# A change to a kernel

A Trainium2 kernel in raw Bass. Each change is traced through the code before it is run; then its result is given, and at the end why.

## The inputs

From the reference program:

~~~python
D_MODEL = 1024
BATCH = 1
SEQ = 512
DEPTH = 1
HEAD_DIM = 128
MIX_WIDTH = D_MODEL
GDN_WIDTH = MIX_WIDTH // 2
RET_WIDTH = MIX_WIDTH - GDN_WIDTH
GDN_HEADS = GDN_WIDTH // HEAD_DIM
RET_HEADS = RET_WIDTH // HEAD_DIM
SHORT_CONV = 4
FFN_CONV = 3
D_FF = ((8 * D_MODEL // 3 + 255) // 256) * 256
CHUNK = 64
RET_ROPE_BASE = 10000.0
EPS = 1e-6
IN_SPLITS = (GDN_WIDTH, GDN_WIDTH, GDN_WIDTH, GDN_WIDTH, GDN_HEADS, GDN_HEADS,
             RET_WIDTH, RET_WIDTH, RET_WIDTH, RET_WIDTH)
IN_COLS = 4 * GDN_WIDTH + 2 * GDN_HEADS + 4 * RET_WIDTH
DEPTH_2 = 2
N_MIXERS = 3
HEAD_DIM_2 = 64
BLOCK = 128
D_FF_2 = 4 * D_MODEL
A_HEADS = D_MODEL // HEAD_DIM_2
A_GROUPS = ((128, 1, 6), (512, 4, 5), (2048, 16, 5))
B_HEADS = D_MODEL // (2 * HEAD_DIM_2)
C_HEADS = D_MODEL // HEAD_DIM_2
C_KV_HEADS = 4
C_GROUP = C_HEADS // C_KV_HEADS
GRID_W = 64
ROPE_THETA = 10000.0
AXIS_ROPE_DIM = HEAD_DIM_2 // 2
NUM_BUCKETS = 32
REL_MAX_DISTANCE = 1024
REL_BIAS_HEADS = A_HEADS
def setup_inputs(seed=0):
    out = dict(first_inputs(seed))
    for name, value in second_inputs(seed + 1).items():
        if name != "x":
            out[name + "_2"] = value
    return out
def setup_inputs(seed=0):
    import zlib
    import numpy as np
    out = dict(_drawn_inputs(seed))
    spreads = {}
    factors = {'gdn_norm_w': 5.841,
     'mlp_norm_w': 3.957,
     'norm_mix_g_2': 4.802,
     'norm_final_g_2': 8.258,
     'b_lambda_2': 5.019,
     'b_subln_g_2': 45.772,
     'norm_mlp_g_2': 3.367}
    for name, (base, spread) in spreads.items():
        noise = np.random.default_rng([zlib.crc32(name.encode()), seed]).standard_normal(out[name].shape)
        drawn = base * np.exp(spread * noise) if base else spread * noise
        out[name] = __import__('jax').numpy.asarray(drawn.astype(out[name].dtype))
    for name, factor in factors.items():
        out[name] = (out[name] * factor).astype(out[name].dtype)
    return out
~~~

## The kernel

This version passes the check below. Parts that the changes do not touch are left out, as marked.

~~~python
import math
from contextlib import ExitStack
import numpy as np
import concourse.bass as bass
from concourse import mybir
F32 = mybir.dt.float32
F32R = mybir.dt.float32r
ALU = mybir.AluOpType
ACT = mybir.ActivationFunctionType
AX_X = mybir.AxisListType.X
P = 128
SEQ = 512
D = 1024
KD = D // P
TOK = SEQ // P
# ... lines 16 to 25 left out
HD = 64
BUCKETS = 32
DIFF_HEADS = 8
# ... lines 29 to 31 left out
GC = 256
UNIT = KD * GC
def t5_bucket(rel):
    half = BUCKETS // 2
# ... lines 36 to 67 left out
        at, n = CONST_AT[name]
# ... lines 69 to 98 left out
        for half, delta in enumerate(deltas):
# ... lines 100 to 123 left out
class Projection:
    units = 0
    groups = 0
    def __init__(self, weights, kt, upg, cols, step, iters):
        self.view = weights.rearrange("(k p) n -> p k n", p=P)
        self.kt, self.upg, self.cols, self.step, self.iters = kt, upg, cols, step, iters
# ... lines 130 to 134 left out
        self.norm = False
def build(nc, t, out):
# ... lines 137 to 142 left out
    def region(*specs):
        with ExitStack() as own:
            return [own.enter_context(nc.sbuf_tensor(n, s, d)) for n, s, d in specs]
    with ctx:
        hT = sb("hT", [P, KD, SEQ])
# ... lines 148 to 164 left out
        mean_head, mean_model = const("mean_head"), const("mean_model")
        eps = const("eps")
        def par_col(name, n=0):
            return par[:, PAR_AT[name] + n:PAR_AT[name] + n + 1]
# ... lines 169 to 174 stand in the diff
            ("g_A", [P, TOK, 4, P], F32), ("g_T", [P, TOK, 4, P], F32), ("g_rv", [P, TOK, 4, P], F32), ("g_rp", [P, TOK, SEQ], F32),
            ("proj", [P, 32, SEQ], F32), ("g_u", [P, 4, P], F32), ("g_S", [P, 4, P], F32), ("g_small", [P, 16, 16], F32))
        g_m, g_dT = (hT[:, 4 * i:4 * i + 4, :].rearrange("p c (h d) -> p c h d", h=4) for i in range(2))
        _, ab_raw, ab_both, ffn_rows, one_hot, rel_bias, bias_rows = region(
            ("early_behind", [P, (2 * KD + 24) * SEQ], F32), ("ab_raw", [P, KD, 8], F32), ("ab_both", [P, KD, 16], F32R), ("ffn_rows", [P, 2, P], F32), ("one_hot", [BUCKETS, RB_COLS], F32),
            ("rel_bias", [BUCKETS, HEADS], F32), ("bias_rows", [HEADS, RB_COLS], F32))
        a_vn, a_vc, a_vb, a_s, a_pT, a_fold, a_q, a_k, a_v, a_near, a_stat = region(
# ... lines 182 to 185 left out
        b_v, b_at, b_q, b_k, b_vT, b_bias, b_lam, b_small = region(
            ("b_v", [P, TOK, D], F32), ("b_at", [P, 2, TOK, SEQ], F32), ("b_q", [P, KD, SEQ], F32),
            ("b_k", [P, KD, SEQ], F32), ("b_vT", [P, KD, SEQ], F32), ("b_bias", [P, 2, 2, 896], F32), ("b_lam", [P, 4, HD], F32),
# ... lines 189 to 208 left out
        r_model, r_head = r_cols[:, 0:TOK], r_cols[:, TOK:TOK + 8 * TOK]
# ... lines 210 to 224 left out
        h_ready = sem("h_ready")
        norm_sq, norm_six, norm_two, norm_r, norm_hi, norm_lo = (
            sem(n) for n in ("norm_sq", "norm_six", "norm_two", "norm_r", "norm_hi", "norm_lo"))
# ... lines 228 to 232 left out
        def at(name):
            if name not in stages:
                stages[name] = sem(name)
            return stages[name]
# ... lines 237 to 248 left out
        p_q, p_k, p_v, p_o, p_in, p_dn = [], [], [], [], [], []
        for layer, (qkv, wo) in enumerate((("a_w_qkv_2", "a_w_o_2"), ("b_w_qkv_2", "b_w_o_2"))):
# ... lines 251 to 253 left out
            for half in range(2):
                f = half * D_FF2 // 2
                p_in.append(Projection(t["mlp_w_in_2"][layer], KD, 1, (f, f + GC), 2 * GC, 4))
                p_dn.append(Projection(t["mlp_w_out_2"][layer, f:f + D_FF2 // 2, :], KD, 2, (0, GC), 2 * GC, 2))
            phases += [p_q[-1], p_k[-1], p_v[-1], p_o[-1], p_in[-2], p_dn[-2], p_in[-1], p_dn[-1]]
        phases[-1].last = True
        residual_from = {1: p_out, 2: p_down[1], 4: p_o[0], 5: p_dn[1], 6: p_o[1], 7: p_dn[3]}
        for ph in residual_from.values():
            ph.norm = True
        IN_PLACE_BEFORE = {3: 0, 8: 8}
        LAST = 8
        N_UNITS = phases[-1].u0 + phases[-1].per * phases[-1].iters
# ... lines 266 to 272 stand in the diff
            BESIDE[2 + h, "late"] = [("ro", h)]
        def norm_ring(n):
            return [("norm", n), ("norm_b", n)]
        ring = []
        ring += [("x", f) for f in range(4)] + [("par",)] + [("x", f) for f in range(4, KD)]
        ring += norm_ring(0) + [("ffn0",), ("ab",)] + [("bias", n) for n in range(RB_COLS // SEQ)] + [("gc",)]
        ring += [("R", c) for c in range(TOK)]
        ring += [("l2", 0), ("l2", 1)] + [("l2_b", n) for n in range(8)]
        for name in ("gram", "qk"):
            ring += [(name, c) for c in range(TOK)]
        ring += [("rot", n) for n in range(4)]
        for name in ("rv", "A0"):
            ring += [(name, c) for c in range(TOK)]
        ring += [("rot", n) for n in range(4, 8)]
        for n in range(1, LEVELS):
            ring += [("P", n, c) for c in range(TOK)] + BESIDE.get(n, [])
            ring += [("Z", n, c) for c in range(TOK)] + BESIDE.get((n, "late"), [])
            if n < LEVELS - 1:
                ring += [("T", n, c) for c in range(TOK)]
        for c in range(TOK):
            ring += ([("ks", c)] if c else []) + [("u", c), ("o", c)] + ([("ds", c)] if c < TOK - 1 else [])
            if c == 1:
                ring += [("rms_b", n) for n in range(4, 8)]
            elif c == 2:
                ring += [("x_again", f) for f in range(4)]
        ring += [("rms", 0)] + [("rms_b", n) for n in range(4)] + [("x_again", f) for f in range(4, KD)]
        ring += norm_ring(1)
        ring += norm_ring(2) + norm_ring(3)
        ring += [("vn", c) for c in range(len(NEAR_CHUNKS))] + [("vc", c) for c in range(4)] + [("vb", c) for c in range(4)]
        for n in range(len(A_UNITS) + A_LAG):
            ring += [("s", n)] if n < len(A_UNITS) else []
            ring += [("pt", n - A_LAG)] if n >= A_LAG else []
        ring += [("z_tok",)] + [("zb", g) for g in range(3)]
        ring += norm_ring(4)
        ring += norm_ring(5)
        ring += [("bv", n) for n in range(2 * TOK)]
        for n in range(B_UNITS + B_LAG + 1):
            if n < B_UNITS:
# ... lines 311 to 330 stand in the diff
            i, before = ring_place[key]
            return bank[i], ring_free[i], before
        def ring_group(pe, key):
            b, free, before = ring_slot(key)
            if before:
                pe.wait_ge(free, before)
            return b
        def ring_filled(ins):
            ins.then_inc(ring_ready, 1)
        def ring_read(eng, key):
            b, free, before = ring_slot(key)
            eng.wait_ge(ring_ready, ring_at[key] + 1)
            return b
        def ring_done(eng, ins, key):
            b, free, before = ring_slot(key)
            ins.then_inc(free, 1)
            eng.wait_ge(free, before + 1)
        def ring_taken(eng, key):
            b, free, before = ring_slot(key)
            eng.wait_ge(free, before + 1)
# ... lines 351 to 359 left out
        def group_left(eng, ph, n):
            eng.wait_ge(bank_free, ph.g0 + n + 3)
        PARTS = ((0, 4), (4, 6), (6, 8))
        def residual_part(eng, n, part):
            if n == 0:
                ring_taken(eng, ("x", PARTS[part][1] - 1))
            elif n in IN_PLACE_BEFORE:
                eng.wait_ge(h_ready, IN_PLACE_BEFORE[n] + PARTS[part][1])
            else:
                group_left(eng, residual_from[n], part + 1)
        def done(eng, ins, what, value):
            ins.then_inc(what, 1)
            eng.wait_ge(what, value)
# ... lines 373 to 410 left out
        def _(sp):
            sp.dma_start(consts[:, 0:FIRST_CONSTS], t["consts"][:, 0:FIRST_CONSTS]).then_inc(consts_loaded, 16)
            for half in range(2):
                cols = slice(half * SEQ, (half + 1) * SEQ)
                sp.dma_start(x_rows[:, :, cols], t["x"][0].rearrange("(c p) d -> p c d", p=P)[:, :, cols]).then_inc(x_loaded[half], 16)
            for ph in phases:
                weight_loads(sp, ph)
            for n in range(8):
                half, c = divmod(n, TOK)
                ring_taken(sp, ("y", n))
                sp.dma_start(out[0, c * P:(c + 1) * P, half * SEQ:(half + 1) * SEQ],
                             x_rows[:, c, half * SEQ:(half + 1) * SEQ]).then_inc(stored, 16)
# ... lines 423 to 425 left out
        def mixer_pool(pool):
# ... lines 427 to 447 left out
            pool.dma_start(x_rows[:, :, :], t["x"][0].rearrange("(c p) d -> p c d", p=P)).then_inc(at("x_loaded_again"), 16)
# ... lines 449 to 512 left out
        def project(pe, ph, hi, lo, tiles_ready=None, norms=(), pairs_ready=None, order=range(KD), between=None):
            def three(j, g, tile, k, src, start, final):
                b = proj_bank[2 * g + tile]
                cols = slice(k * GC + tile * P, k * GC + tile * P + P)
                nc.tensor.matmul(b[:, :], w_hi[:, j % 2, cols], hi[src], start=start, stop=False)
                nc.tensor.matmul(b[:, :], w_hi[:, j % 2, cols], lo[src], start=False, stop=False)
                return nc.tensor.matmul(b[:, :], w_lo[:, j % 2, cols], hi[src], start=False, stop=final)
            def round_(it, by_tile):
                for g in range(2):
                    pe.wait_ge(bank_free, it * 2 + ph.g0 + g + 1)
                    for q in range(ph.upg):
# ... lines 524 to 533 left out
                        elif pairs_ready and g == 0:
# ... lines 535 to 549 left out
                        if by_tile and j < len(norms):
                            norm_tensor(pe, norms[j])
# ... lines 552 to 559 left out
            elif ph.iters > begin:
                with pe.Fori(begin, ph.iters) as it:
                    round_(it, False)
        def norm_tensor(pe, n):
            b = ring_group(pe, ("norm", n))
            pe.wait_ge(norm_six, n + 1)
            pe.wait_ge(norm_two, n + 1)
            for c in range(TOK):
                for f in (0, 6):
# ... lines 569 to 574 stand in the diff
            four_products(pe, key, lambda c: r[:, 4 * n + c:4 * n + c + 1].broadcast_to([P, P]), lambda c: ident)
        def head_sums(pe, key, squares, ready, tiles, weight):
            b = ring_group(pe, key)
            for k, n in enumerate(tiles):
                pe.wait_ge(ready, n + 1)
                for c in range(TOK):
                    ins = nc.tensor.matmul(b[:, 4 * k + c:4 * k + c + 1], squares(n)[:, c * P:(c + 1) * P], weight[:, 0:1],
                                           start=True, stop=True)
            ring_filled(ins)
        def four_transposes(pe, key, src):
            b = ring_group(pe, key)
            for i in range(4):
                ins = nc.tensor.transpose(b[:, i * P:(i + 1) * P], src(i), ident)
            ring_filled(ins)
        def four_products(pe, key, lhsT, rhs):
            b = ring_group(pe, key)
            for i in range(4):
                ins = nc.tensor.matmul(b[:, i * P:(i + 1) * P], lhsT(i), rhs(i), start=True, stop=True)
            ring_filled(ins)
        def decay_rows(pe):
            b = ring_group(pe, ("gc",))
# ... lines 596 to 598 left out
            ring_filled(nc.tensor.matmul(b[:, 16:32], ones, SMALL["g"], start=True, stop=True))
            for c in range(TOK):
                four_products(pe, ("R", c), lambda h: col("g", c, h).broadcast_to([P, P]), lambda h: upper)
        def unit_lengths(pe, half):
            head_sums(pe, ("l2", half), lambda n: sq4[:, n % 4, :], at("l2_sq"), range(4 * half, 4 * half + 4), ones)
        def length_rows(pe, half):
            pe.wait_ge(at("l2_r"), half + 1)
            for n in range(4 * half, 4 * half + 4):
                spread(pe, ("l2_b", n), r_head, n)
        def half_products(pe, key, n, lhsT, rhs):
            b = ring_group(pe, key)
# ... lines 610 to 612 left out
            ring_filled(ins)
        def grams(pe):
            ring_taken(pe, ("l2_b", 7))
# ... lines 616 to 620 left out
        def turn(pe, half):
            group_left(pe, p_ret[half], 1)
            for n in range(4 * half, 4 * half + 4):
                b = ring_group(pe, ("rot", n))
                ring_filled(nc.tensor.matmul(b[:, :], const("turn"), proj[:, 16 + n, :], start=True, stop=True))
# ... lines 626 to 738 left out
        def attention_a_tensor(pe):
            group_left(pe, p_v[0], 3)
            for group, (name, v) in enumerate((("vn", a_vn), ("vc", a_vc), ("vb", a_vb))):
                for c in range(v.shape[1]):
# ... lines 743 to 745 left out
                    ring_filled(ins)
            for n in range(len(A_UNITS) + A_LAG + 1):
                if n < len(A_UNITS):
                    group, h, _, _ = A_UNITS[n]
                    rows = a_rows(h)
                    b = ring_group(pe, ("s", n))
# ... lines 752 to 754 left out
                    ring_filled(ins)
                if A_LAG <= n < len(A_UNITS) + A_LAG:
                    m = n - A_LAG
                    pe.wait_ge(at("p_ready"), m + 1)
                    four_transposes(pe, ("pt", m), lambda i: a_s[:, m % 4, i * P:(i + 1) * P])
                if n > A_LAG:
                    weighted_values(pe, n - A_LAG - 1)
        def weighted_values(pe, n):
# ... lines 763 to 767 left out
            cols = (h - (0, 6, 10)[group]) * HD
            ring_taken(pe, (name, v.shape[1] - 1))
            ring_taken(pe, ("pt", n))
            for k, (i, c) in enumerate(a_parts(n)):
                o = queries(proj_bank[pair % 2][rows, :], group, i)
                pairs = group == 0
                ins = nc.tensor.matmul(o, v[:, c, cols:cols + HD], a_pT[:, n % 2, k * P:(k + 1) * P],
                                       start=not pairs or k % 2 == 0, stop=not pairs or k % 2 == 1)
            ins.then_inc(at("pv_ready"), 1)
            if n == len(A_UNITS) - 1:
                pe.wait_ge(at("z_ready_a"), 1)
                pe.wait_ge(at("fold_loaded"), 32)
                b = ring_group(pe, ("z_tok",))
                ring_filled(nc.tensor.matmul(b[:, 0:64], a_fold[:, :], a_stat[:, 216:280], start=True, stop=True))
# ... lines 782 to 784 left out
        def attention_b_tensor(pe):
            group_left(pe, p_v[1], 3)
            for n in range(2 * TOK):
                four_transposes(pe, ("bv", n), lambda i: b_vT[:, 4 * (n % 2) + i, (n // 2) * P:(n // 2 + 1) * P])
            for n in range(B_UNITS + B_LAG + 1):
                h, i = divmod(n, 4)
                if n < B_UNITS:
                    for j in range(2):
                        rows = slice(64 * j, 64 * j + 64)
                        b = ring_group(pe, ("bs", n, j))
                        ring_filled(nc.tensor.matmul(b[:, :], b_q[rows, h, i * P:(i + 1) * P], b_k[rows, h, :], start=True, stop=True))
                if B_LAG <= n < B_UNITS + B_LAG:
# ... lines 797 to 820 stand in the diff
            pe.wait_ge(consts_loaded, 16)
            for f in range(KD):
                pe.wait_ge(x_loaded[f // 4], 16)
                if f == 4:
                    pe.wait_ge(rows_loaded, 16 * len(PAR_ROWS))
                    b = ring_group(pe, ("par",))
                    ring_filled(nc.tensor.transpose(b[:, 0:PAR_N], par_rows[0:PAR_N, :], ident[0:PAR_N, 0:PAR_N]))
                four_transposes(pe, ("x", f), lambda c: x_rows[:, c, f * P:(f + 1) * P])
            project(pe, p_conv, N_HI, N_LO, (norm_lo, 0), (0,))
            pe.wait_ge(at("ffn_rows_loaded"), 32)
            b = ring_group(pe, ("ffn0",))
            nc.tensor.transpose(b[:, 0:P], ffn_rows[:, 0, :], ident)
            rest = FFN_CONV_ROWS - P
            ring_filled(nc.tensor.transpose(b[:, P:FFN_CONV_ROWS], ffn_rows[0:rest, 1, :], ident[0:rest, 0:rest]))
            pe.wait_ge(at("ab_lo"), 1)
            b = ring_group(pe, ("ab",))
            for c in range(TOK):
                for k in range(KD):
                    n = slice(c * P, (c + 1) * P)
# ... lines 840 to 842 left out
            ring_filled(ins)
            pe.wait_ge(at("bias_in"), 32)
            for n in range(RB_COLS // SEQ):
                b = ring_group(pe, ("bias", n))
                ring_filled(nc.tensor.matmul(b[0:HEADS, :], rel_bias[:, :], one_hot[:, n * SEQ:(n + 1) * SEQ], start=True, stop=True))
# ... lines 848 to 860 left out
                project(pe, p_down[half], FF_HI, FF_LO, pairs_ready=(ff_lo_ready, 1 + half * half_a // 2))
            layer_tensor(pe, 0, 2, attention_a_tensor)
# ... lines 863 to 873 stand in the diff
                act.wait_ge(w_used, it * per + v0 - 1)
            act.activation(w_hi[:, s, :], raw[:, s, :], ACT.Copy).then_inc(hi_ready, 1)
# ... lines 876 to 880 left out
        def rounds(eng, ph, mine, own_per, split, group, early=None, between=None):
# ... lines 882 to 892 left out
            loop = ph.iters - 1 if ph.norm else ph.iters
            if loop == 1:
                round_(0, True)
            elif loop:
# ... lines 897 to 913 left out
        def next_split(eng, n, split, j):
            ph = residual_from.get(n)
            if n == 0:
                split(eng, j, j)
# ... lines 918 to 924 stand in the diff
            name, w0 = {0: ("attn_norm", 0), 1: ("mlp_norm", 0), 4: ("mlp_g", 0), 5: ("mix_g", KD), 6: ("mlp_g", KD)}[n]
            return par_col(name, w0 + f)
        def squared(act, n, part):
            a, b = PARTS[part]
            done(act, act.activation(scratch[:, a:b, :], hT[:, a:b, :], ACT.Square), norm_sq, 3 * n + part + 1)
        def norm_scalar(act, n):
            ph = residual_from.get(n)
            if ph:
                own_splits(act, ph, split_hi)
            for part, (a, b) in enumerate(PARTS):
                if part == 1 and n:
                    next_split(act, n, split_hi, 0)
                residual_part(act, n, part)
                if n in SPLIT:
                    for f in range(a, b):
                        done(act, act.activation(n_hi[:, f, :], hT[:, f, :], ACT.Copy, scale=input_weight(n, f)),
                             norm_hi, KD * SPLIT[n] + f + 1)
                if n:
                    squared(act, n, part)
                elif part == 1:
                    next_split(act, n, split_hi, 0)
            if n == 0:
                for part in range(3):
                    squared(act, n, part)
            own_act(act, act.activation(act_mark[:, :], eps, ACT.Sqrt))
            next_split(act, n, split_hi, 1)
            b = ring_read(act, ("norm", n))
            ring_done(act, act.activation(r_model, b[:, 0:TOK], ACT.Sqrt, bias=eps), ("norm", n))
# ... lines 953 to 958 stand in the diff
                                                       ALU.mult, ALU.subtract), norm_lo, KD * SPLIT[n] + f + 1)
            if ph:
                own_splits(dve, ph, split_lo)
            low(*PARTS[0])
            if ph:
                residual_group(dve, ph, ph.iters - 1, 0)
            low(*PARTS[1])
# ... lines 966 to 968 left out
            low(*PARTS[2])
            dve.wait_ge(norm_sq, 3 * n + 3)
            done(dve, dve.tensor_tensor(scratch[:, 6, :], scratch[:, 6, :], scratch[:, 7, :], ALU.add), norm_two, n + 1)
# ... lines 972 to 977 stand in the diff
            else:
                ring_done(dve, dve.tensor_copy(rstd[:, :], b[:, :]), ("norm_b", n))
            if n in IN_PLACE:
                name, count = IN_PLACE[n]
                for f in range(KD):
                    done(dve, dve.scalar_tensor_tensor(hT[:, f, :], hT[:, f, :], par_col(name, f), rstd[:, :], ALU.mult, ALU.mult),
                         h_ready, count + f + 1)
# ... lines 985 to 987 left out
        def conv_gates_scalar(act):
# ... lines 989 to 995 left out
            own_act(act, act.activation(S["e"], S["e"], ACT.Exp, scale=-1.0))
            done(act, act.activation(S["l"], S["e"], ACT.Ln, bias=ones[:, 0:1]), at("ln_ready"), 1)
            done(act, act.activation(a_log_b, a_log_b, ACT.Exp), at("ealog_ready"), 1)
            done(act, act.activation(by_head(S["beta"]), ab[:, :, 4:8], ACT.Exp, scale=-1.0), at("exp_b"), 1)
        def decays_scalar(act):
            S = SMALL
            ring_taken(act, ("gc",))
            done(act, act.activation(S["eg"], S["gcum"], ACT.Exp), at("eg_ready"), 1)
            done(act, act.activation(S["cd"], S["glast"], ACT.Exp), at("cd_ready"), 1)
            for c in range(TOK):
                b = ring_read(act, ("R", c))
# ... lines 1007 to 1009 left out
            for c in range(TOK):
                ring_taken(act, ("R", c))
                for h in range(4):
                    act.activation(g_dT[:, c, h, :], g_dT[:, c, h, :], ACT.Exp, bias=col("neg_gcum", c, h))
                    ins = act.activation(g_m[:, c, h, :], g_m[:, c, h, :], ACT.Exp, bias=col("gcum", c, h), scale=-1.0)
                done(act, ins, at("decay_ready"), c + 1)
        def head_roots(act, key, n):
            b = ring_read(act, key)
            ring_done(act, act.activation(r_head[:, 4 * n:4 * n + 16], b[:, 0:16], ACT.Sqrt, bias=eps), key)
        def silu_gates(act, ph, tile, k):
            group_left(act, ph, 1)
            gates = proj[:, tile:tile + 4, :]
            done(act, act.activation(gates, gates, ACT.Silu), at("silu_gate"), k)
        def mixer_scalar(act):
            def take(key, dst):
                b = ring_read(act, key)
                ring_done(act, act.activation(dst, quad(b), ACT.Copy), key)
# ... lines 1027 to 1106 left out
        def mlp_scalar(act, layer):
            for half in range(2):
                n = 2 * layer + half
                def group(it, g):
# ... lines 1111 to 1113 left out
                    done(act, act.activation(ff_hi[:, bass.ds(it * 4 + 2 * g, 2), :], scratch[:, 2 * g:2 * g + 2, :], ACT.Copy),
                         at("sq_hi"), it * 2 + 8 * n + g + 1)
                rounds(act, p_in[n], a_own, 2, split_hi, group)
                rounds(act, p_dn[n], a_own, 0, split_hi, no_group)
        def attention_a_scalar(act):
            for name, v in (("vn", a_vn), ("vc", a_vc), ("vb", a_vb)):
                for c in range(v.shape[1]):
                    b = ring_read(act, (name, c))
                    ring_done(act, act.activation(v[:, c, :], b[:, 0:3 * P], ACT.Copy), (name, c))
            pairs = 0
            for n in range(len(A_UNITS) + A_LAG + 1):
# ... lines 1125 to 1136 left out
                if A_LAG <= n < len(A_UNITS) + A_LAG:
                    m = n - A_LAG
                    b = ring_read(act, ("pt", m))
                    if m >= 2:
                        act.wait_ge(at("pv_ready"), m - 1)
                    ring_done(act, act.activation(a_pT[:, m % 2, :], b[:, :], ACT.Copy), ("pt", m))
                if n > A_LAG:
                    m = n - A_LAG - 1
                    _, h, _, tiles = A_UNITS[m]
                    if h % 2 == 1 and tiles[-1] == 3:
                        act.wait_ge(at("pv_ready"), m + 1)
                        done(act, act.activation(a_q[:, h // 2, :], proj_bank[h // 2 % 2][:, :], ACT.Copy), at("pair_taken"), pairs + 1)
# ... lines 1149 to 1151 left out
            for n in range(KD):
                act.wait_ge(at("att_ready"), n + 1)
                done(act, act.activation(ATT_HI[n], a_q[:, n, :], ACT.Copy), at("att_hi"), n + 1)
        def attention_b_scalar(act):
            for n in range(2 * TOK):
                b = ring_read(act, ("bv", n))
                ring_done(act, act.activation(b_v[:, n // 2, (n % 2) * SEQ:(n % 2 + 1) * SEQ], b[:, :], ACT.Copy), ("bv", n))
# ... lines 1159 to 1165 stand in the diff
                    act.wait_ge(at("bm_neg"), n + 1)
                    for j in range(2):
                        e = b_s[:, n % 4, j, :]
# ... lines 1169 to 1171 left out
                if B_LAG <= n < B_UNITS + B_LAG:
                    h, i = divmod(n - B_LAG, 4)
                    b = ring_read(act, ("at", n - B_LAG))
# ... lines 1175 to 1182 stand in the diff
                if n == B_EARLY:
                    roots(0)
            roots(1)
            for n in range(KD):
                ring_taken(act, ("brms_b", n))
                done(act, act.activation(ATT_HI[n], b_q[:, n, :], ACT.Copy), at("att_hi"), KD + n + 1)
        @block.scalar
        def _(act):
            def rows(name, r0, n):
                return t[name].rearrange("a (r c) -> (a r) c", c=P)[r0:r0 + n, :]
            order = [("gdn_conv", t["gdn_conv_w"][0].rearrange("j (r c) -> (j r) c", c=P)),
                     ("attn_norm", rows("attn_norm_w", 0, KD)), ("mlp_norm", rows("mlp_norm_w", 0, KD)),
                     ("final_norm", t["final_norm_w"].rearrange("(r c) -> r c", c=P)),
                     ("mix_g", rows("norm_mix_g_2", 0, 2 * KD)), ("mlp_g", rows("norm_mlp_g_2", 0, 2 * KD)),
                     ("norm_final", t["norm_final_g_2"].rearrange("(r c) -> r c", c=P)),
# ... lines 1198 to 1202 left out
            ring_taken(act, ("par",))
            norm_scalar(act, 0)
            act.wait_ge(ab_loaded, 16 * 3)
            done(act, act.activation(ab_hi, ab_raw[:, :, :], ACT.Copy), at("ab_hi"), 1)
            def conv_last_tap(it, g):
                for tile in range(2):
# ... lines 1209 to 1211 left out
                    else:
                        group_left(act, p_conv, it * 2 + g)
                    w = par[:, bass.ds(it * 4 + PAR_AT["gdn_conv"] + 36 + n, 1)]
                    done(act, act.activation(proj[:, bass.ds(it * 4 + n, 1), :], taken[:, n, :].unsqueeze(1), ACT.Copy, scale=w),
# ... lines 1216 to 1238 left out
            norm_scalar(act, 5)
            layer_scalar(act, 1, attention_b_scalar)
# ... lines 1241 to 1250 stand in the diff
            def scaled(it, g):
                for tile in range(2):
# ... lines 1253 to 1278 left out
        def gate_inputs(dve):
            b = ring_read(dve, ("ab",))
            ring_done(dve, dve.tensor_reduce(ab, b[:, 0:64].rearrange("p (c w e) -> p c e w", w=2, e=8), AX_X, ALU.add), ("ab",))
            own_dve(dve, dve.tensor_tensor(ab, ab, r_model.unsqueeze(2).broadcast_to([P, TOK, 8]), ALU.mult))
# ... lines 1283 to 1293 left out
        def decays_vector(dve):
            S = SMALL
            b = ring_read(dve, ("gc",))
            ring_done(dve, dve.tensor_copy(g_small[:, 5:7, :].rearrange("p a c -> p (a c)"), b[:, 0:32]), ("gc",))
# ... lines 1298 to 1456 left out
        def layer_vector(dve, layer, attention):
# ... lines 1458 to 1461 left out
            def low(n):
                dve.wait_ge(at("att_hi"), KD * layer + n + 1)
                done(dve, dve.tensor_tensor(ATT_LO[n], q[:, n, :], ATT_HI[n].bitcast(F32), ALU.subtract),
                     at("att_lo"), KD * layer + n + 1)
            attention(dve, low)
            residual(dve, p_o[layer])
        def mlp_vector(dve, layer):
            for half in range(2):
# ... lines 1470 to 1477 left out
                def low(it, g):
                    dve.wait_ge(at("sq_hi"), it * 2 + 8 * n + g + 1)
                    done(dve, dve.tensor_tensor(ff_lo[:, bass.ds(it * 4 + 2 * g, 2), :], scratch[:, 2 * g:2 * g + 2, :],
                                                ff_hi[:, bass.ds(it * 4 + 2 * g, 2), :].bitcast(F32), ALU.subtract),
                         at("sq_lo"), it * 2 + 8 * n + g + 1)
                rounds(dve, p_in[n], d_own, 2, split_lo, low, rectified)
                residual(dve, p_dn[n])
        def attention_a_vector(dve, low):
# ... lines 1486 to 1496 left out
            for n, (group, h, hh, tiles) in enumerate(A_UNITS):
                b = ring_read(dve, ("s", n))
                nt = len(tiles)
                if n >= 4:
                    dve.wait_ge(ring_ready, ring_at[("pt", n - 4)] + 1)
# ... lines 1502 to 1530 left out
            b = ring_read(dve, ("z_tok",))
            four = z_four.rearrange("p (e i) -> p e i", i=TOK)
            ring_done(dve, dve.tensor_tensor(four, b[:, 0:64].rearrange("p (e i) -> p e i", i=TOK), over(fold_mask[:, 0:4], 16), ALU.mult), ("z_tok",))
# ... lines 1534 to 1546 left out
            for n in range(KD):
                for g, rows, last in (((0, slice(0, P), n == 2),) if n < 3 else ((1, slice(0, P), False),) if n < 5 else
                                      ((1, slice(0, 64), True), (2, slice(64, P), False)) if n == 5 else ((2, slice(0, P), n == 7),)):
                    b = ring_read(dve, ("zb", g))
                    o = a_q[rows, n, :]
                    ins = dve.tensor_tensor(o, o, b[rows, :], ALU.mult)
                    if last:
                        own_dve(dve, ins)
                        ins = dve.tensor_copy(b_mark[:, 0:1], b_mark[:, 1:2])
                        ring_done(dve, ins, ("zb", g))
# ... lines 1557 to 1560 left out
                if n:
                    low(n - 1)
            low(KD - 1)
        def attention_b_vector(dve, low):
# ... lines 1565 to 1571 left out
            own_dve(dve, dve.tensor_scalar(sub, par_col("subln"), 1.0 - LAMBDA_INIT, None, ALU.mult))
            def difference(n):
# ... lines 1574 to 1577 left out
                e = b_s[:, n % 4]
                own_dve(dve, dve.tensor_scalar(e[:, 1, :], e[:, 1, :], r[:, 1:2], neg_lam, ALU.mult, ALU.mult))
                done(dve, dve.scalar_tensor_tensor(e[:, 0, :], e[:, 0, :], r[:, 0:1], e[:, 1, :], ALU.mult, ALU.add),
# ... lines 1581 to 1587 stand in the diff
                ring_done(dve, dve.scalar_tensor_tensor(o, o, sub, b[:, :], ALU.mult, ALU.mult), ("brms_b", n))
            for n in range(B_UNITS):
                h, i = divmod(n, 4)
# ... lines 1591 to 1595 left out
                for j in range(2):
                    b = ring_read(dve, ("bs", n, j))
                    ring_done(dve, dve.tensor_tensor_reduce(
                        b_s[:, n % 4, j, :], b[:, :], b_bias[:, h % 2, j, i * P:i * P + SEQ], 1.0, -FAR, ALU.add, ALU.max,
                        accum_out=b_small[:, k + j:k + j + 1]), ("bs", n, j))
                done(dve, dve.tensor_scalar(b_small[:, 8 + k:10 + k], b_small[:, k:k + 2], -1.0, None, ALU.mult),
                     at("bm_neg"), n + 1)
                if n >= 2:
                    difference(n - 2)
                if n == B_EARLY + 1:
# ... lines 1606 to 1618 stand in the diff
            dve.memset(g_u[:, :, :], 0.0).then_inc(ff_lo_ready, 1)
            dve.wait_ge(bank_free, 2)
            own_dve(dve, dve.memset(b_mark[:, :], 0.0))
            for f in range(KD):
                if f == 4:
                    b = ring_read(dve, ("par",))
                    ring_done(dve, dve.tensor_copy(par[:, :], b[:, 0:PAR_N]), ("par",))
                    w0, w1 = PAR_AT["final_norm"], PAR_AT["mix_g"]
                    done(dve, dve.tensor_tensor(both_w[:, :], par[:, w0:w0 + KD], par[:, w1:w1 + KD], ALU.mult), at("weights_multiplied"), 1)
                b = ring_read(dve, ("x", f))
                ring_done(dve, dve.tensor_copy(hT[:, f, :], b[:, :]), ("x", f))
# ... lines 1630 to 1652 left out
            b = ring_read(dve, ("ffn0",))
            ring_done(dve, dve.tensor_copy(ffn_w[:, :], b[:, 0:FFN_CONV_ROWS]), ("ffn0",))
            gate_inputs(dve)
            for n in range(RB_COLS // SEQ):
                b = ring_read(dve, ("bias", n))
                ring_done(dve, dve.tensor_copy(bias_rows[:, n * SEQ:(n + 1) * SEQ], b[0:HEADS, :]), ("bias", n))
# ... lines 1659 to 1670 left out
            ring_taken(dve, ("x_again", KD - 1))
# ... lines 1672 to 1680 left out
            mlp_vector(dve, 0)
            norm_vector(dve, 5)
            layer_vector(dve, 1, attention_b_vector)
# ... lines 1684 to 1689 stand in the diff
    from concourse import mybir as _mybir
    from concourse.bass_utils import run_bass_kernel_spmd as _run
    nc = _bacc.Bacc("TRN2", target_bir_lowering=False, num_devices=1)
# ... lines 1693 to 1705 left out
~~~

## The check

Each version is built for the chip and then run in the instruction-level simulator with its race detector on. The run must end, and the outputs must be finite and agree with the reference within bounds. A version can fail by a data race, a semaphore race, a deadlock, NaN or inf, wrong values, a read of memory that it has not written, or a refusal by the build. The simulator fills memory that was never written with NaN and refuses most reads of bytes that still belong to an earlier tile.

## Change 1, to the kernel above

~~~diff
--- before.py
+++ after.py
@@ -169,6 +169,7 @@
         def tiles_of(v):
             return [v[:, k, :] for k in range(v.shape[1])]
         _, x_rows = region(("x_behind", [P, KD, SEQ], F32), ("x_rows", [P, TOK, D], F32))
+        (h_w,) = region(("h_w", [P, KD, SEQ], F32))
         n_hi, n_lo, ff_hi, ff_lo = region(("n_hi", [P, KD, SEQ], F32R), ("n_lo", [P, KD, SEQ], F32R),
                                           ("ff_hi", [P, KD * 2, SEQ], F32R), ("ff_lo", [P, KD * 2, SEQ], F32R))
         g_A, g_T, g_rv, g_rp, proj, g_u, g_S, g_small = region(
@@ -266,7 +267,13 @@
         A_UNITS = [(0, h, h, (2 * half, 2 * half + 1)) for h in range(6) for half in range(2)]
         A_UNITS += [(1, 6 + h, h, (0, 1, 2, 3)) for h in range(5)] + [(2, 11 + h, h, (0, 1, 2, 3)) for h in range(5)]
         A_LAG, B_LAG, B_UNITS = 3, 3, 4 * DIFF_HEADS
-        B_EARLY = 4 * 6 + B_LAG + 2
+        B_FIRST = 5
+        B_EARLY = 4 * B_FIRST + B_LAG + 5
+        def b_values(n):
+            head, k = divmod(n - B_LAG - TOK, TOK)
+            if head < 0:
+                return None
+            return head, tuple(range(TOK)) if head == DIFF_HEADS - 1 else (k,)
         BESIDE = {1: [(name, c) for name in ("kt", "vt") for c in range(TOK)], 6: [("rms", 1)]}
         for h in range(RET_HEADS):
             BESIDE[2 + h] = [("rs", h, j) for j in range(TOK)]
@@ -311,20 +318,20 @@
                 ring += [("bs", n, 0), ("bs", n, 1)]
             if B_LAG <= n < B_UNITS + B_LAG:
                 ring += [("at", n - B_LAG)]
-            if n > B_LAG and (n - B_LAG) % 4 == 0:
-                ring += [("bo", (n - B_LAG) // 4 - 1)]
+            if b_values(n) and b_values(n)[1][-1] == TOK - 1:
+                ring += [("bo", b_values(n)[0])]
             if n == B_EARLY:
                 ring += [("brms", 0)]
             elif n == B_EARLY + 2:
-                ring += [("brms_b", k) for k in range(6)]
-        ring += [("brms", 1)] + [("brms_b", n) for n in (6, 7)]
-        ring += norm_ring(6) + norm_ring(7)
-        ring += [("y", n) for n in range(8)]
-        BANKS = {"bs": (0, 1, 2, 3), "s": (2, 3, 4), "pt": (5, 6, 7)}
+                ring += [("brms_b", k) for k in range(B_FIRST)]
+        ring += [("brms", 1)] + [("brms_b", n) for n in range(B_FIRST, DIFF_HEADS)]
+        ring += norm_ring(6)
+        ring += [("y", n) for n in range(4)] + [("norm", 7)] + [("y", n) for n in range(4, 8)]
+        BANKS = {("norm", 7): (0,), **{("y", n): (1, 2, 3, 4) for n in range(4, 8)}, "bs": (0, 1, 2, 3), "at": (5, 6, 7), "bo": (4,), "brms": (5, 6, 7), "brms_b": (5, 6, 7), "s": (2, 3, 4), "pt": (5, 6, 7)}
         BANKS.update({name: tuple(range(8)) for name in MIXER_RING})
         ring_at, ring_place, used_at, uses = {}, {}, [-1] * 8, [0] * 8
         for n, key in enumerate(ring):
-            i = min(BANKS.get(key[0], (4, 5, 6, 7)), key=lambda k: used_at[k])
+            i = min(BANKS.get(key) or BANKS.get(key[0], (4, 5, 6, 7)), key=lambda k: used_at[k])
             ring_at[key], ring_place[key] = n, (i, uses[i])
             used_at[i], uses[i] = n, uses[i] + 1
         def ring_slot(key):
@@ -569,6 +576,8 @@
                     ins = nc.tensor.matmul(b[:, c:c + 1], scratch[:, f, c * P:(c + 1) * P], mean_model[:, 0:1],
                                            start=f == 0, stop=f == 6)
             ring_filled(ins)
+            if n == 7:
+                return
             pe.wait_ge(norm_r, n + 1)
             spread(pe, ("norm_b", n), r_model, 0)
         def spread(pe, key, r, n):
@@ -797,24 +806,27 @@
                     m = n - B_LAG
                     pe.wait_ge(at("diff_ready"), m + 1)
                     four_transposes(pe, ("at", m), lambda k: b_s[:, m % 4, 0, k * P:(k + 1) * P])
-                if n > B_LAG and (n - B_LAG) % 4 == 0:
-                    head = (n - B_LAG) // 4 - 1
-                    b = ring_group(pe, ("bo", head))
-                    ring_taken(pe, ("bv", 2 * TOK - 1))
-                    ring_taken(pe, ("at", 4 * head + 3))
-                    for k in range(TOK):
+                if b_values(n):
+                    head, parts = b_values(n)
+                    b = ring_slot(("bo", head))[0]
+                    if parts[0] == 0:
+                        ring_group(pe, ("bo", head))
+                        ring_taken(pe, ("bv", 2 * TOK - 1))
+                        ring_taken(pe, ("at", 4 * head + 3))
+                    for k in parts:
                         ins = nc.tensor.matmul(b[:, :], b_v[:, k, head * P:(head + 1) * P], b_at[:, head % 2, k, :],
                                                start=k == 0, stop=k == TOK - 1)
-                    ring_filled(ins)
+                    if parts[-1] == TOK - 1:
+                        ring_filled(ins)
                 if n == B_EARLY:
-                    head_sums(pe, ("brms", 0), lambda n: b_vT[:, n, :], at("brms_sq"), range(6), mean_head)
+                    head_sums(pe, ("brms", 0), lambda n: b_vT[:, n, :], at("brms_sq"), range(B_FIRST), mean_head)
                 elif n == B_EARLY + 2:
                     pe.wait_ge(at("brms_r"), 1)
-                    for k in range(6):
+                    for k in range(B_FIRST):
                         spread(pe, ("brms_b", k), r_head, k)
-            head_sums(pe, ("brms", 1), lambda n: b_vT[:, n, :], at("brms_sq"), (6, 7), mean_head)
+            head_sums(pe, ("brms", 1), lambda n: b_vT[:, n, :], at("brms_sq"), range(B_FIRST, DIFF_HEADS), mean_head)
             pe.wait_ge(at("brms_r"), 2)
-            for n in (6, 7):
+            for n in range(B_FIRST, DIFF_HEADS):
                 spread(pe, ("brms_b", n), r_head, n)
         @block.tensor
         def _(pe):
@@ -863,11 +875,13 @@
             mlp_tensor(pe, 0, 3)
             layer_tensor(pe, 1, 4, attention_b_tensor)
             mlp_tensor(pe, 1, 5)
-            norm_tensor(pe, 7)
             for n in range(8):
                 half, c = divmod(n, TOK)
-                pe.wait_ge(h_ready, IN_PLACE_BEFORE[LAST] + 4 * half + 4)
-                four_transposes(pe, ("y", n), lambda i: hT[:, 4 * half + i, c * P:(c + 1) * P])
+                if n == 4:
+                    group_left(pe, p_dn[3], 3)
+                    norm_tensor(pe, 7)
+                pe.wait_ge(h_ready, KD + 4 * half + 4)
+                four_transposes(pe, ("y", n), lambda i: h_w[:, 4 * half + i, c * P:(c + 1) * P])
         def split_hi(act, v0, s, it=0, per=0):
             act.wait_ge(w_loaded[s], it * (8 * per) + 16 * (v0 // 2 + 1))
             if v0 >= 2:
@@ -918,7 +932,7 @@
             elif ph and not ph.last:
                 split(eng, ph.u0 + ph.iters * ph.per + j, j)
         SPLIT = {0: 0, 1: 1, 2: 2, 4: 3, 5: 4, 6: 5}
-        IN_PLACE = {2: ("final_norm", 0), 7: ("norm_final", 8)}
+        IN_PLACE = {2: ("final_norm", 0)}
         def input_weight(n, f):
             if n == 2:
                 return both_w[:, f:f + 1]
@@ -953,6 +967,10 @@
         def norm_vector(dve, n):
             ph = residual_from.get(n)
             def low(a, b):
+                if n == 7:
+                    for f in range(a, b):
+                        done(dve, dve.tensor_scalar(h_w[:, f, :], hT[:, f, :], par_col("norm_final", f), None, ALU.mult),
+                             h_ready, KD + f + 1)
                 for f in range(a, b) if n in SPLIT else ():
                     dve.wait_ge(norm_hi, KD * SPLIT[n] + f + 1)
                     done(dve, dve.scalar_tensor_tensor(n_lo[:, f, :], hT[:, f, :], input_weight(n, f), n_hi[:, f, :].bitcast(F32),
@@ -972,6 +990,8 @@
             next_split(dve, n, split_lo, 1)
             ring_taken(dve, ("norm", n))
             done(dve, dve.reciprocal(r_model, r_model), norm_r, n + 1)
+            if n == 7:
+                return
             b = ring_read(dve, ("norm_b", n))
             if n == 3:
                 ring_done(dve, dve.tensor_tensor(rstd[:, :], rstd[:, :], b[:, :], ALU.mult), ("norm_b", n))
@@ -1159,7 +1179,7 @@
             act.wait_ge(at("lam_sums"), 1)
             done(act, act.activation(b_small[:, 40:42], b_small[:, 40:42], ACT.Exp), at("lam_exp"), 1)
             def roots(part):
-                b, cols = ring_read(act, ("brms", part)), (slice(0, 24), slice(24, 32))[part]
+                b, cols = ring_read(act, ("brms", part)), (slice(0, 4 * B_FIRST), slice(4 * B_FIRST, 32))[part]
                 ring_done(act, act.activation(r_head[:, cols], b[:, 0:cols.stop - cols.start], ACT.Sqrt, bias=eps), ("brms", part))
             for n in range(B_UNITS + B_LAG + 1):
                 if n < B_UNITS:
@@ -1175,8 +1195,8 @@
                     if h >= 2:
                         act.wait_ge(ring_ready, ring_at[("bo", h - 2)] + 1)
                     ring_done(act, act.activation(b_at[:, h % 2, :, i * P:(i + 1) * P], quad(b), ACT.Copy), ("at", n - B_LAG))
-                if n > B_LAG and (n - B_LAG) % 4 == 0:
-                    head = (n - B_LAG) // 4 - 1
+                if b_values(n) and b_values(n)[1][-1] == TOK - 1:
+                    head = b_values(n)[0]
                     b = ring_read(act, ("bo", head))
                     ring_done(act, act.activation(b_q[:, head, :], b[:, :], ACT.Copy), ("bo", head))
                     done(act, act.activation(b_vT[:, head, :], b_q[:, head, :], ACT.Square), at("brms_sq"), head + 1)
@@ -1241,10 +1261,11 @@
             norm_scalar(act, 6)
             mlp_scalar(act, 1)
             norm_scalar(act, 7)
-            for n in range(8):
+            act.wait_ge(norm_r, 8)
+            for n in range(0, 8, 2):
                 half, c = divmod(n, TOK)
                 b = ring_read(act, ("y", n))
-                ring_done(act, act.activation(x_rows[:, c, half * SEQ:(half + 1) * SEQ], b[:, :], ACT.Copy), ("y", n))
+                ring_done(act, act.activation(x_rows[:, c, half * SEQ:(half + 1) * SEQ], b[:, :], ACT.Copy, scale=r_model[:, c:c + 1]), ("y", n))
         def ffn_vector(dve, half):
             ph = p_up[half]
             r0 = (0, half_a // 2)[half]
@@ -1581,7 +1602,7 @@
                      at("diff_ready"), n + 1)
             def reciprocals(part):
                 ring_taken(dve, ("brms", part))
-                r = r_head[:, (0, 24)[part]:(24, 32)[part]]
+                r = r_head[:, (0, 4 * B_FIRST)[part]:(4 * B_FIRST, 32)[part]]
                 done(dve, dve.reciprocal(r, r), at("brms_r"), part + 1)
             def head_scaled_b(n):
                 b, o = ring_read(dve, ("brms_b", n)), b_q[:, n, :]
@@ -1606,13 +1627,14 @@
                     reciprocals(0)
             difference(B_UNITS - 2)
             difference(B_UNITS - 1)
-            for n in range(6):
+            for n in range(B_FIRST):
                 head_scaled_b(n)
+            low(0)
             reciprocals(1)
-            for n in range(KD):
+            for n in range(1, KD):
                 low(n)
-                if n >= 4 and n < 6:
-                    head_scaled_b(n + 2)
+                if n < DIFF_HEADS - B_FIRST + 1:
+                    head_scaled_b(B_FIRST - 1 + n)
         @block.vector
         def _(dve):
             dve.memset(g_S[:, :, :], 0.0).then_inc(bank_free, 2)
@@ -1684,6 +1706,10 @@
             norm_vector(dve, 6)
             mlp_vector(dve, 1)
             norm_vector(dve, 7)
+            for n in range(1, 8, 2):
+                half, c = divmod(n, TOK)
+                b = ring_read(dve, ("y", n))
+                ring_done(dve, dve.tensor_scalar(x_rows[:, c, half * SEQ:(half + 1) * SEQ], b[:, :], r_model[:, c:c + 1], None, ALU.mult), ("y", n))
 def kernel(**inputs):
     import numpy as _np
     import concourse.bacc as _bacc
~~~

### Trace

1. Hunks, in order.
   - `h_w` is a new region of [P, KD, SEQ] F32, 16 KiB per partition.
   - `B_FIRST = 5`. `B_EARLY` goes from 4*6+3+2 = 29 to 4*5+3+5 = 28. `b_values(n)` spreads a head's value matmuls over steps.
   - Ring: `("bo", head)` is placed where its last part falls; `brms_b` 0..4 sit at `B_EARLY + 2`; `norm_b` 7 is dropped; `("norm", 7)` stands between y3 and y4.
   - Banks: `at`, `brms`, `brms_b` in (5,6,7); `bo` in 4; norm 7 in 0; y4..y7 in 1..4.
   - PE: `norm_tensor` returns early for n = 7; `bo` matmuls are split; `head_sums` and `spread` use `B_FIRST`; the y transposes read `h_w`.
   - DVE: `low` for n = 7 writes `h_w` and increments `h_ready`; `norm_vector` returns early; it copies the odd y tiles.
   - ACT: root columns, the `bo` condition, and the even y tiles scaled by `r_model`.
   - DVE tail: `head_scaled_b` for 0..4, then the rest interleaved with `low`.

2. Where does `h_w` lie? `region` returns from inside `with ExitStack()`, so its space is released and the next region starts at the same place. `h_w` covers the 16 KiB of `x_behind`, which is also `n_hi`; `x_rows` sits over `n_lo`. Are `n_hi` reads over by norm 7? Its last readers are the `p_in[3]` matmuls. DVE enters norm 7 after the first `p_dn[3]` round, which PE issues later, and the Trainium skill's TensorE page says matmuls start and complete in program order. `ff_hi` begins at 32 KiB. No live bytes are hit.

3. `h_ready` counts: norm 2 leaves 8. For n = 7, `low` raises it to `KD + f + 1`, that is 9..16, and PE waits for 12 and 16. These agree. `low` at n = 7 lacks the `norm_hi` wait that the split norms have, and it reads `hT` that DVE itself has just updated. The skill's VectorE page warns that a same-engine read after a write needs a wait. Whether `residual_group` waits on its own increment is in left-out lines, so this stays undecided.

4. Final y: PE fills y0..y3, then `group_left(pe, p_dn[3], 3)`, norm 7 in bank 0, then y4..y7. That matches the ring order. `r_model[:, c:c + 1]` holds one value per token of chunk c, and the transposed y tile has tokens on partitions. ACT waits `norm_r` 8; DVE made the reciprocal itself through `done`. An SBUF [P,1] scalar with a PSUM input is legal on both engines.

5. `b_values`: divmod(n-7, 4). n = 7 gives head 0, part 0; n = 10 gives part 3 and closes it. n = 31..34 carry head 6; n = 35 gives head 7 with all four parts. The loop ends at 35, so every head closes. Bank 4 holds only `bo` here, so no other start lands in the open group.

6. Is `b_at` overwritten early? Head 2's first `at` is m = 8, at n = 11, and ACT waits for `("bo", 0)`, filled at n = 10. PE waits `("at", 4*head + 3)` at part 0, which covers all four. For head 7, `at` 28 at n = 31 needs `bo` 5, closed at n = 30. This order is sound provided PE gets past n = 30.

7. `brms` 0 at n = 28: the squares of heads 0..4 are needed. Head 4 closes at n = 26, so ACT raises `brms_sq` to 5 there. ACT runs `roots(0)` at n = 28; DVE runs `reciprocals(0)` at n = 29, inside its range of 32. DVE at 29 waits for ACT step 28, which needs `bm_neg` 29 and `at` 25; the latter needs `diff_ready` 26 from DVE step 27. No cycle there.

8. n = 30 on PE: it fills `bs` 30, then `at` 27 (`diff_ready` 28, given by DVE at n = 29 before `reciprocals(0)`), and closes `bo` 5. Then `pe.wait_ge(at("brms_r"), 1)` passes and `for k in range(B_FIRST): spread(pe, ("brms_b", k), r_head, k)` starts. Can five groups be placed? `"brms_b": (5, 6, 7)` gives three banks. The least-recently-used choice gives `brms_b` 0, 1, 2 one bank each, and `brms_b` 3 then takes the bank of `brms_b` 0.

9. `spread` calls `four_products`, which calls `ring_group`: `if before: pe.wait_ge(free, before)`. For `brms_b` 3, `before` counts the release of `brms_b` 0. That release is only `ring_done(..., ("brms_b", n))` in `head_scaled_b`. DVE calls it after its whole unit loop: `difference(B_UNITS - 2)`, `difference(B_UNITS - 1)`, `for n in range(B_FIRST): head_scaled_b(n)`.

10. Can DVE get there? Step 30 finds `bs` 30 filled. Step 31 does `ring_read(dve, ("bs", 31, j))`. Those groups are issued by PE at n = 31, after the `spread` loop of n = 30, where PE is held. So PE waits for DVE to release `brms_b` 0, and DVE waits for PE to fill `("bs", 31, 0)`. ACT cannot help: it never releases a `brms_b` bank.

11. Why did the earlier version get through? There `B_EARLY + 2` was 31: `bs` 31 was already filled before PE blocked on its fifth `brms_b` of six in four banks, and DVE could finish its units and drain the banks. Moving to 30 puts one `bs` step behind the block. Could `MIXER_RING` override the bank set? Its contents are left out; it is written over the mixer names, and the diff states an explicit entry for `brms_b`. With the default four banks, five groups would still block at the fifth.

12. Remaining DVE tail: `low(0)`, `reciprocals(1)`, then n = 1, 2, 3 scale heads 5, 6, 7 before `low(5)` onward. In itself this is consistent, but it lies past the block.

13. Weighing: the undecided same-engine read in norm 7 comes far later. The cycle at n = 30 depends only on fixed program order and three banks for five groups, so it occurs on every schedule. The forecast is a hang in the second layer's attention, with PE held on the release of `brms_b` 0 and DVE held on `bs` 31.

Verdict before the run: it deadlocks (chance of passing: 3 in 100).

### Result

The version deadlocked.

~~~text
DeadlockException: Deadlock detected!
simulate(): machine quiescent with 47 timeline(s) still parked — deadlock:
  core 0 I-1043: parked on SemWait { wait: SyncWait { sync_type: semaphore, id: 123, ant_name: Some("norm_sq"), wait_mode: sem_ge_imm, wait_value: Some(19), wait_reg: None }, receive_overhead_ns: 35 }
  core 0 I-13407: parked on SemWait { wait: SyncWait { sync_type: semaphore, id: 113, ant_name: Some("ring_ready"), wait_mode: sem_ge_imm, wait_value: Some(365), wait_reg: None }, receive_overhead_ns: 7 }
  core 0 I-13951: parked on SemWait { wait: SyncWait { sync_type: semaphore, id: 109, ant_name: Some("lo_ready"), wait_mode: sem_ge_reg, wait_value: None, wait_reg: Some("SP_tmp_612") }, receive_overhead_ns: 0 }
  core 0 I-6706: parked on SemWait { wait: SyncWait { sync_type: semaphore, id: 121, ant_name: Some("ring_free7"), wait_mode: sem_ge_imm, wait_value: Some(56), wait_reg: None }, receive_overhead_ns: 29 }
[cut]
~~~

## Trying a fix

Steps 8 to 11 found it. The parked wait for ring_free7 at 56 is likely PE's for `brms_b` 3; ring_ready at 365 is likely DVE's for `("bs", 31, 0)`. The message is cut. Repair: start the spreads at step 31, after the last scores, by setting `B_EARLY` to 29.

~~~diff
--- before.py
+++ after.py
@@ -269,5 +269,5 @@
         A_LAG, B_LAG, B_UNITS = 3, 3, 4 * DIFF_HEADS
         B_FIRST = 5
-        B_EARLY = 4 * B_FIRST + B_LAG + 5
+        B_EARLY = 4 * B_FIRST + B_LAG + 6
         def b_values(n):
             head, k = divmod(n - B_LAG - TOK, TOK)
~~~

PE now fills both `bs` 31 groups and `at` 28 before it blocks on `brms_b` 3, so DVE can finish its units and release `brms_b` 0 and 1. `reciprocals(0)` falls at DVE step 30, still in range, and `at` 28 only needs `bo` 5, closed at step 30. The ring follows the same constant. The remaining risk is a hidden fault in the new final norm, whose reads of `hT` rest on left-out waits. Chance of passing: 77 in 100.

The patched version passed the check.

The run confirms that with `B_EARLY` at 29 the deadlock is gone and no second fault shows in the simulator; the patched version was not run on a chip. The patch cures the fault. It gives up one step of the earlier placement, for the head sums as well as for the spreads; both then stand where they stood before the change, at steps 29 and 31, though the first batch has five heads instead of six. The note before the run named too little for `at` 28: `bo` 5 is what ACT's copy waits for, while PE's transposes also wait for `diff_ready` 29, which DVE gives at step 30 before `reciprocals(0)`. Moving only the two `B_EARLY + 2` places to step 31, in the ring and on PE, would leave the sums at step 28; that was not run.

## Why change 1 failed

The rule comes from the code: each engine runs its program in order, and `ring_group` hands out a bank again only after its last release. Before the change the spreads stood at step 31, behind the last `bs` groups, so DVE could reach `head_scaled_b(0)`. A chip would hang as well: the Trainium skill's page on hangs lists unsatisfiable semaphore waits as a cause (not run).

The trace in hindsight. Steps 8 to 10 decided it and hold. The "only" of step 9 holds in the printed lines, since ACT has just `ring_taken(act, ("brms_b", n))`, which waits. Step 11's contrast with the earlier version holds too.

Steps 2 and 3 leaned on left-out residual lines. The hang settles neither doubt, because norm 7 comes later; the patched version keeps those lines, and its simulator run ended clean. Step 11 left `MIXER_RING` open; the result fits `brms_b` not being in it.

To carry over. When a burst of PSUM groups is moved earlier in an in-order PE program, count groups against banks: for each group that must wait for a bank, check that the release it waits for needs nothing, directly or through another engine, that PE issues after that wait.
